# A change to a kernel

A Trainium2 kernel in Tile. Each change is traced through the code before it is run; then its result is given, and at the end why.

## The inputs

From the reference program:

~~~python
D_MODEL = 1024
BATCH = 1
SEQ = 1024
DEPTH = 2
N_BRANCH = 4
BRANCH_W = D_MODEL // 4
FOURIER_GROUPS = 4
FOURIER_GW = BRANCH_W // FOURIER_GROUPS
CONV_WIDTH = 31
CONV_PAD = CONV_WIDTH // 2
LN_EPS = 1e-5
HEAD_DIM = 64
HEADS_PER_GROUP = BRANCH_W // HEAD_DIM
DILATED_CFG = ((128, 1), (512, 4), (2048, 16))
N_ATT_GROUPS = len(DILATED_CFG)
ATT_QKV_W = N_ATT_GROUPS * HEADS_PER_GROUP * HEAD_DIM
ROPE_THETA = 10000.0
NEG_BIG = -1e30
POOL_SIZES = (2, 4, 8, 16)
POOL_GROUPS = len(POOL_SIZES)
POOL_GW = BRANCH_W // POOL_GROUPS
NORM_EPS = 1e-6
IN_A = BRANCH_W
IN_B = 2 * BRANCH_W
IN_C = 3 * ATT_QKV_W
IN_D = BRANCH_W
IN_VALUE = IN_A + IN_B + IN_C + IN_D
D_IN = IN_VALUE + N_BRANCH * BRANCH_W
SPLIT_POINTS = (IN_A, IN_A + IN_B, IN_A + IN_B + IN_C, IN_VALUE)
kernel_name = "hybrid_parallel_gated_mixer_encoder"
_drawn_inputs = setup_inputs
def setup_inputs(seed: int = 0) -> dict:
    key = jax.random.key(seed)
    ks = jax.random.split(key, 16)
    f32 = jnp.float32
    def nrm(k, shape, fan_in):
        return jax.random.normal(k, shape, f32) * (fan_in ** -0.5)
    return {
        "x": jax.random.normal(ks[0], (BATCH, SEQ, D_MODEL), f32),
        "norm_g": 1.0 + 0.05 * jax.random.normal(ks[1], (DEPTH, D_MODEL), f32),
        "w_in": nrm(ks[2], (DEPTH, D_MODEL, D_IN), D_MODEL),
        "w_fourier": nrm(ks[3], (DEPTH, BRANCH_W, BRANCH_W), BRANCH_W),
        "conv_w": nrm(ks[4], (DEPTH, CONV_WIDTH, BRANCH_W), CONV_WIDTH),
        "conv_b": 0.02 * jax.random.normal(ks[5], (DEPTH, BRANCH_W), f32),
        "conv_ln_g": 1.0 + 0.05 * jax.random.normal(ks[6], (DEPTH, BRANCH_W), f32),
        "conv_ln_b": 0.02 * jax.random.normal(ks[7], (DEPTH, BRANCH_W), f32),
        "w_pw": nrm(ks[8], (DEPTH, BRANCH_W, BRANCH_W), BRANCH_W),
        "w_pool": nrm(ks[9], (DEPTH, POOL_GROUPS, POOL_GW, POOL_GW), POOL_GW),
        "pool_scale": 1.0 + 0.1 * jax.random.normal(ks[10], (DEPTH, BRANCH_W), f32),
        "w_branch": nrm(ks[11], (DEPTH, N_BRANCH, BRANCH_W, D_MODEL), BRANCH_W),
        "w_gate": nrm(ks[12], (DEPTH, N_BRANCH, D_MODEL, D_MODEL), D_MODEL),
        "b_gate": 0.1 * jax.random.normal(ks[13], (DEPTH, N_BRANCH, D_MODEL), f32),
        "w_out": nrm(ks[14], (DEPTH, D_MODEL, D_MODEL), D_MODEL),
        "final_g": 1.0 + 0.05 * jax.random.normal(ks[15], (D_MODEL,), f32),
    }
def setup_inputs(seed=0):
    import zlib
    import numpy as np
    out = dict(_drawn_inputs(seed))
    spreads = {}
    factors = {'conv_b': 5.53, 'conv_ln_g': 3.534, 'conv_ln_b': 8.0, 'b_gate': 2.677}
    for name, (base, spread) in spreads.items():
        noise = np.random.default_rng([zlib.crc32(name.encode()), seed]).standard_normal(out[name].shape)
        drawn = base * np.exp(spread * noise) if base else spread * noise
        out[name] = __import__('jax').numpy.asarray(drawn.astype(out[name].dtype))
    for name, factor in factors.items():
        out[name] = (out[name] * factor).astype(out[name].dtype)
    return out
~~~

## The kernel

This version passes the check below. Parts that the changes do not touch are left out, as marked.

~~~python
from contextlib import ExitStack, contextmanager
import numpy as np
import concourse.bass as bass
import concourse.tile as tile
from concourse import mybir
from concourse._compat import with_exitstack
F32 = mybir.dt.float32
F32R = mybir.dt.float32r
AF = mybir.ActivationFunctionType
ALU = mybir.AluOpType
P = 128
S = 1024
H = 512
KC = 8
DEPTH = 2
TAPS = 31
NEG = -8e30
SLOTW = 1040
AHEAD = 300
MANUAL = False
LAG = 4
LAGT = 2
LATER = 1500
NH, NM, NA, NT = 16, 8, 11, 10
U_A, U_CA, U_CG, U_Q, U_K, U_V, U_D, U_GP = 0, 2, 4, 6, 12, 18, 24, 26
C_G, C_CW, C_CB, C_LG, C_LB, C_PS, C_BG, C_N = 0, 8, 70, 72, 74, 76, 78, 110
K_ID, K_M, K_M2, K_BC, K_BS, K_ED, K_IS, K_SG, K_O1, K_O2, K_N = (
    0, 128, 384, 512, 640, 768, 800, 802, 804, 806, 808)
class Net:
    def __init__(self, ctx, tc, a):
        self.tc, self.nc, self.a = tc, tc.nc, a
        pool = lambda name, bufs, **k: ctx.enter_context(tc.tile_pool(name=name, bufs=bufs, **k))
        self.cst = pool("cst", 1)
        self.wp = pool("wp", 3)
        self.sp = pool("sp", 1)
        self.tp = pool("tp", NT)
        self.sm = pool("sm", 4)
        self.ps = pool("ps", 4, space=bass.MemoryType.PSUM)
        self.dr = pool("dr", 1, space=bass.MemoryType.DRAM)
        self.lanes = {}
    def start(self, lane, gen):
        self.lanes.setdefault(lane, []).append(gen)
    def step(self, lane):
        q = self.lanes[lane]
        while q:
            try:
                next(q[0])
                return
            except StopIteration:
                q.pop(0)
    def tick(self):
        for lane in list(self.lanes):
            self.step(lane)
    def wait(self, n):
        for _ in range(n):
            yield
    def finish(self, lane):
        while self.lanes.get(lane):
            self.step(lane)
    def slot(self, name, dt=F32, w=S, tag="A"):
        shape, bufs = {"H": (S, NH), "M": (S, NM), "A": (SLOTW, NA)}[tag]
        return self.sp.tile([P, shape], dt, tag=tag, name=name, bufs=bufs)[:, :w]
    @contextmanager
    def later(self, n):
        self.tc.cur_priority += n
        yield
        self.tc.cur_priority -= n
    def half_pair(self, name, tag):
        t = self.slot(name, F32R, tag=tag)
        return t[:, 0:H], t[:, H:S]
    def t2(self, name, dt=F32):
        return self.tp.tile([P, H], dt, tag="t", name=name)
    def mm(self, name):
        return self.ps.tile([P, H], F32, tag="mm", name=name, bufs=3)
    def aux(self, name):
        return self.ps.tile([P, H], F32, tag="aux", name=name, bufs=5)
    def split(self, hi, lo, src):
        self.nc.scalar.activation(out=hi, in_=src, func=AF.Copy)
        self.nc.vector.tensor_tensor(out=lo, in0=src, in1=hi.bitcast(F32), op=ALU.subtract)
    def load_unit(self, src, kc=KC, n=P, tag="w", rb=2, b=3):
        raw = self.wp.tile([P, kc, n], F32, tag=tag + "r", name=tag + "r", bufs=rb)
        hi = self.wp.tile([P, kc, n], F32R, tag=tag + "h", name=tag + "h", bufs=b)
        lo = self.wp.tile([P, kc, n], F32R, tag=tag + "l", name=tag + "l", bufs=b)
        with self.tc.high_priority(offset=AHEAD):
            self.nc.sync.dma_start(out=raw, in_=src)
            self.split(hi, lo, raw)
        return hi, lo
    def passes(self, ps, pairs, main=False):
        n = len(pairs)
        for i, ((wh, wl), (xh, xl)) in enumerate(pairs):
            mm = self.nc.tensor.matmul
            mm(ps, wh, xh, start=(i == 0), stop=False)
            mm(ps, wh, xl, start=False, stop=False)
            mm(ps, wl, xh, start=False, stop=(i == n - 1))
            if main and i % 2 == 1:
                self.tick()
    def gemm(self, ps, w, x, hf, main=True):
        self.passes(ps, [((w[0][:, k], w[1][:, k]), xk[hf]) for k, xk in enumerate(x)], main)
    def setup(self):
        nc = self.nc
        self.c = self.cst.tile([P, K_N], F32, name="consts")
        c = self.c
        self.ident = c[:, K_ID:K_ID + P]
        self.mask = c[:, K_M:K_M + 256]
        self.mask2 = c[:, K_M2:K_M2 + P]
        self.sgn = c[:, K_SG:K_SG + 2].unsqueeze(1).to_broadcast([P, H // 4, 2])
        self.par = self.cst.tile([P, DEPTH, C_N], F32, name="params")
        self.fg = self.cst.tile([P, KC], F32, name="fg")
    def load_constants(self):
        dma = self.nc.sync.dma_start
        dma(out=self.c, in_=self.a["consts"])
        dma(out=self.par, in_=self.a["params"])
        dma(out=self.fg, in_=self.a["final_g"])
    def dram_scratch(self):
        self.x1 = self.dr.tile([KC, P, S], F32, name="x1")
    def p(self, l, col):
        return self.par[:, l, col:col + 1]
    def tok_stat(self, chunks, ones, name):
        ps = self.aux(name)
        for j in range(4):
            for i, ch in enumerate(chunks):
                self.nc.tensor.matmul(ps[:, 2 * j:2 * j + 2], ch[:, j * P:(j + 1) * P], ones,
                                      start=(i == 0), stop=(i == len(chunks) - 1))
        return ps[:, 0:8].rearrange("p (j t) -> p j t", t=2)[:, :, 0]
    def rstd(self, var, eps, name):
        nc = self.nc
        t = self.sm.tile([P, 4], F32, tag="r1", name="t_" + name)
        nc.vector.tensor_scalar(out=t, in0=var, scalar1=eps, scalar2=None, op0=ALU.add)
        s = self.sm.tile([P, 4], F32, tag="r2", name="s_" + name)
        nc.scalar.activation(out=s, in_=t, func=AF.Sqrt)
        y = self.sm.tile([P, 4], F32, tag="r3", name="y_" + name)
        nc.vector.reciprocal(out=y, in_=s)
        e = self.sm.tile([P, 4], F32, tag="r4", name="e_" + name)
# ... lines 134 to 137 left out
        return y
    def spread(self, st, name):
        ps = self.aux(name)
        for j in range(4):
            self.nc.tensor.transpose(ps[:, j * P:(j + 1) * P], st[:, j:j + 1].to_broadcast([P, P]), self.ident)
        return ps
    def sq_acc(self, acc, x, first):
        nc = self.nc
        if first:
            nc.scalar.activation(out=acc, in_=x, func=AF.Square)
        else:
            q = self.t2("sq")
            nc.scalar.activation(out=q, in_=x, func=AF.Square)
            nc.vector.tensor_tensor(out=acc, in0=acc, in1=q, op=ALU.add)
    def norm(self, acc, xs, gcol, emit, name):
        nc = self.nc
        yield from self.wait(2)
        var = self.tok_stat([acc], self.c[:, K_O1:K_O1 + 2], "v_" + name)
        y = self.rstd(var, 1e-6, name)
        yield from self.wait(3)
        r = self.spread(y, "r_" + name)
        for k in range(KC):
            t = self.t2("nt")
            nc.vector.scalar_tensor_tensor(out=t, in0=xs[k], scalar=gcol(k), in1=r, op0=ALU.mult, op1=ALU.mult)
            emit(k, t)
    def new_h(self):
        return [[None, None] for _ in range(KC)]
    def h_emit(self, h, hf):
        def emit(k, t):
            h[k][hf] = self.half_pair(f"h{k}_{hf}", "H")
            self.split(*h[k][hf], t)
        return emit
    def first_norm(self):
        nc = self.nc
        self.h = self.new_h()
        for hf in range(2):
            xs = []
            acc = self.t2("acc")
            for k in range(KC):
                if k % 2 == 0:
                    pair = self.slot(f"x0_{hf}_{k}", tag="M").rearrange("p (d t) -> p d t", d=2)
                x = pair[:, k % 2]
                with self.tc.high_priority(offset=10 * AHEAD * (1 - hf)):
                    nc.sync.dma_start(out=x, in_=self.a["xT"][k, :, hf * H:hf * H + H])
                self.sq_acc(acc, x, k == 0)
                xs.append(x)
            if hf == 0:
                with self.tc.high_priority(offset=9 * AHEAD):
                    self.load_constants()
            self.start("norm", self.norm(acc, xs, lambda k: self.p(0, C_G + k), self.h_emit(self.h, hf), f"n0_{hf}"))
            if hf == 0:
                self.finish("norm")
    def half_unit(self, w, hf, evac):
        ps = self.mm("z")
        self.gemm(ps, w, self.h, hf)
        evac(hf, ps)
    def in_unit(self, l, u, evac):
        w = self.load_unit(self.a["w_in"][l, u])
        for hf in range(2):
            self.half_unit(w, hf, evac)
    def first_units(self, l, units):
        ws = [self.load_unit(self.a["w_in"][l, u]) for u, _ in units]
        for hf in range(2):
            if hf == 1:
                self.finish("norm")
            for w, (_, evac) in zip(ws, units):
                self.half_unit(w, hf, evac)
    def perm_dst(self, ap, g, hf):
        if g == 0:
            return ap[:, hf * H:hf * H + H]
        r = 4 if g == 1 else 16
        n = H // r
        return ap.rearrange("p (r n) -> p r n", r=r)[:, :, hf * n:(hf + 1) * n]
    def perm_src(self, ap, g):
        if g == 0:
            return ap
        return ap.rearrange("p (n r) -> p r n", r=4 if g == 1 else 16)
    def rope_unit(self, l, u, g, cos, sin, name):
        nc = self.nc
        hi, lo = self.slot(name + "h", F32R), self.slot(name + "l", F32R)
        def evac(hf, ps):
            sl = slice(hf * H, hf * H + H)
            t, r = self.t2("rt"), self.t2("rot")
            nc.scalar.activation(out=t, in_=ps, func=AF.Copy)
            for b in (0, 64):
                nc.sync.dma_start(out=r[b:b + 32], in_=t[b + 32:b + 64])
                nc.sync.dma_start(out=r[b + 32:b + 64], in_=t[b:b + 32])
            nc.vector.tensor_tensor(out=t, in0=t, in1=cos[:, sl], op=ALU.mult)
            nc.vector.tensor_tensor(out=r, in0=r, in1=sin[:, sl], op=ALU.mult)
            nc.vector.tensor_tensor(out=r, in0=r, in1=t, op=ALU.add)
            self.split(self.perm_dst(hi, g, hf), self.perm_dst(lo, g, hf), self.perm_src(r, g))
        self.in_unit(l, u, evac)
        return hi, lo
    def v_unit(self, l, u, g):
        vt = self.slot("vt", tag="M")
        def evac(hf, ps):
            self.nc.scalar.activation(out=self.perm_dst(vt, g, hf), in_=self.perm_src(ps, g), func=AF.Copy)
        self.in_unit(l, u, evac)
        return vt
    def v_tiles(self, vt, g, where):
        nc = self.nc
        L = (1024, 256, 64)[g]
        full, edge = [], []
        if g == 2:
            full = [j * P for j in range(8)]
        else:
            for base in range(0, S, L):
                edge += [base, base + L - 64]
                full += list(range(base + 64, base + L - 64, P))
        for offs, rows, nm in ((full, P, "vf"), (edge, 64, "ve")):
            if not offs:
                continue
            hi, lo = self.slot(nm + "h", F32R, tag="M"), self.slot(nm + "l", F32R, tag="M")
            for b in range(0, len(offs), 4):
                part = offs[b:b + 4]
                ps = self.aux("vtr")
                for i, o in enumerate(part):
                    nc.tensor.transpose(ps[:rows, i * P:(i + 1) * P], vt[:, o:o + rows], self.ident)
                    cs = slice((b + i) * P, (b + i + 1) * P)
                    where[o] = (hi[:rows, cs], lo[:rows, cs], rows)
                cs = slice(b * P, (b + len(part)) * P)
                self.split(hi[:rows, cs], lo[:rows, cs], ps[:rows, :len(part) * P])
                yield
    def att_group(self, l, hp, g, cos, sin, done):
        q = self.rope_unit(l, U_Q + 2 * g + hp, g, cos, sin, "q")
        k = self.rope_unit(l, U_K + 2 * g + hp, g, cos, sin, "k")
        vt = self.v_unit(l, U_V + 2 * g + hp, g)
        self.start("att", self.att_tiles(l, hp, g, q, k, vt, done))
    def att_tiles(self, l, hp, g, q, k, vt, done):
        nc = self.nc
        v = {}
        yield
        yield from self.v_tiles(vt, g, v)
        o = self.slot(f"o{g}")
        st = self.sm.tile([P, 8, 4], F32, tag="st", name=f"st{g}", bufs=4)
        L = (1024, 256, 64)[g]
        def window(t):
            q0 = t * P
            if g == 2:
                return q0, [q0], self.mask2
            base = q0 // L * L
            a, b = max(base, q0 - 64), min(base + L, q0 + 192)
            m0 = a - (q0 - 64)
            return a, [a, q0 + 64], self.mask[:, m0:m0 + b - a]
        mm = nc.tensor.matmul
        def scores(t):
            s = [self.aux("s0"), self.aux("s1")]
            p = self.t2("p")
            a, _, mask = window(t)
            n = mask.shape[1]
            qs = slice(t * P, t * P + P)
            for u, (x, y) in enumerate(((0, 0), (0, 1), (1, 0))):
                for h in range(2):
                    r = slice(64 * h, 64 * h + 64)
                    mm(s[h][:, :n], q[x][r, qs], k[y][r, a:a + n], start=(u == 0), stop=(u == 2))
            nm = self.sm.tile([P, 2], F32, tag="nm", name="nm", bufs=4)
            for h in range(2):
                nc.vector.tensor_tensor_reduce(out=p[:, h * 256:h * 256 + n], in0=s[h][:, :n], in1=mask, scale=0.125,
                                               scalar=-3.0e38, op0=ALU.add, op1=ALU.max, accum_out=st[:, t, h:h + 1])
            nc.vector.tensor_scalar(out=nm, in0=st[:, t, 0:2], scalar1=-1.0, scalar2=None, op0=ALU.mult)
            for h in range(2):
                ph = p[:, h * 256:h * 256 + n]
                nc.scalar.activation(out=ph, in_=ph, func=AF.Exp, bias=nm[:, h:h + 1], accum_out=st[:, t, 2 + h:3 + h])
            return p
        def transposed(t, p):
            a, chunks, _ = window(t)
            pt = self.aux("pt")
            ph, pl = self.t2("ph", F32R), self.t2("pl", F32R)
            rows = [v[c][2] for c in chunks]
            for ci, c in enumerate(chunks):
                for h in range(2):
                    cs = slice(ci * 256 + h * P, ci * 256 + h * P + P)
                    off = h * 256 + c - a
                    nc.tensor.transpose(pt[:rows[ci], cs], p[:, off:off + rows[ci]], self.ident)
            if len(set(rows)) == 1:
                rs, w = rows[0], 256 * len(rows)
                self.split(ph[:rs, :w], pl[:rs, :w], pt[:rs, :w])
            else:
                for ci, rs in enumerate(rows):
                    cs = slice(ci * 256, ci * 256 + 256)
                    self.split(ph[:rs, cs], pl[:rs, cs], pt[:rs, cs])
            return ph, pl
        def weighted(t, ph, pl):
            q0 = t * P
            _, chunks, _ = window(t)
            pv = self.aux("pv")
            pairs = []
            for ci, c in enumerate(chunks):
                cs = slice(ci * 256, ci * 256 + 256)
                vh, vl, rs = v[c]
                pairs.append(((vh, vl), (ph[:rs, cs], pl[:rs, cs])))
            self.passes(pv[:, 0:256], pairs)
            for h in range(2):
                r = slice(64 * h, 64 * h + 64)
                src = pv[r, h * P:(h + 1) * P]
                if g == 0:
                    dst = o[r, q0:q0 + P]
                elif g == 1:
                    pos = q0 % L
                    dst = o[r].rearrange("p (n d) -> p d n", d=4)[:, q0 // L, pos:pos + P]
                else:
                    src = src.rearrange("p (d n) -> p d n", d=2)
                    dst = o[r].rearrange("p (n d) -> p d n", d=16)[:, 2 * t:2 * t + 2]
                nc.scalar.activation(out=dst, in_=src, func=AF.Copy)
        ps, pts = {}, {}
        for t in range(8 + LAG):
            if t < 8:
                ps[t] = scores(t)
            yield
            if t >= LAG:
                weighted(t - LAG, *pts.pop(t - LAG))
            if LAGT <= t < 8 + LAGT:
                pts[t - LAGT] = transposed(t - LAGT, ps.pop(t - LAGT))
            yield
        if g == 0:
            done.append((o, st))
            return
        sc = self.dr.tile([S, 4], F32, name=f"sc_{l}_{hp}_{g}")
        if g == 1:
            dst = sc.rearrange("(j p r) c -> p r j c", p=P, r=4)
            for r in range(4):
                nc.sync.dma_start(out=dst[:, r], in_=st[:, 2 * r:2 * r + 2])
        else:
            dst = sc.rearrange("(n t two) c -> two n t c", t=8, two=2)
            for two in range(2):
                nc.sync.dma_start(out=dst[two], in_=st[64 * two:64 * two + 64])
        nat = self.sm.tile([P, 8, 4], F32, tag="nat", name=f"nat{g}", bufs=4)
        nc.sync.dma_start(out=nat, in_=sc.rearrange("(t p) c -> p t c", p=P))
        done.append((o, nat))
    def att_mix(self, groups, out_to):
        nc = self.nc
        while len(groups) < 3:
            yield
        yield from self.wait(4)
        sm = lambda nm: self.sm.tile([P, 8, 2], F32, tag="x" + nm, name="x" + nm, bufs=2)
        ms = [st[:, :, 0:2] for _, st in groups]
        ds = [st[:, :, 2:4] for _, st in groups]
        m = sm("m")
        nc.vector.tensor_tensor(out=m, in0=ms[0], in1=ms[1], op=ALU.max)
        nc.vector.tensor_tensor(out=m, in0=m, in1=ms[2], op=ALU.max)
        es = []
        for g in range(3):
            e = sm(f"e{g}")
            nc.vector.tensor_tensor(out=e, in0=ms[g], in1=m, op=ALU.subtract)
            nc.scalar.activation(out=e, in_=e, func=AF.Exp)
            es.append(e)
        z, t = sm("z"), sm("t")
        nc.vector.tensor_tensor(out=z, in0=ds[0], in1=es[0], op=ALU.mult)
        for g in (1, 2):
            nc.vector.tensor_tensor(out=t, in0=ds[g], in1=es[g], op=ALU.mult)
            nc.vector.tensor_tensor(out=z, in0=z, in1=t, op=ALU.add)
        nc.vector.reciprocal(out=z, in_=z)
        for g in range(3):
            nc.vector.tensor_tensor(out=es[g], in0=es[g], in1=z, op=ALU.mult)
        out = groups[0][0]
        for hf in range(2):
            sl = slice(hf * H, hf * H + H)
            for g in range(3):
                f = self.t2("fx").rearrange("p (t h c) -> p t h c", t=4, h=2)
                nc.vector.tensor_copy(out=f, in_=es[g][:, 4 * hf:4 * hf + 4].unsqueeze(3).to_broadcast([P, 4, 2, 64]))
                yield from self.wait(2)
                ps = self.aux("fb")
                for j in range(4):
                    nc.tensor.transpose(ps[:, j * P:(j + 1) * P], f[:, j].rearrange("p h c -> p (h c)"), self.ident)
                og = groups[g][0][:, sl]
                nc.vector.tensor_tensor(out=og, in0=og, in1=ps, op=ALU.mult)
                if g:
                    nc.vector.tensor_tensor(out=out[:, sl], in0=out[:, sl], in1=og, op=ALU.add)
        out_to.append(out)
    def gate_evac(self, gp):
        nc = self.nc
        def evac(hf, ps):
            sl = slice(hf * H, hf * H + H)
            sg = self.t2("sg")
            nc.scalar.activation(out=sg, in_=ps, func=AF.Sigmoid)
            nc.vector.tensor_tensor(out=gp[:, sl], in0=ps, in1=sg, op=ALU.mult)
        return evac
    def gate_path(self, l, n, c):
        gp = self.slot(f"gp{n}{c}")
        self.in_unit(l, U_GP + 2 * n + c, self.gate_evac(gp))
        return gp
    def to_gated(self, ys):
        out = []
        for c in range(2):
            out.append([])
            for hf in range(2):
                g = self.half_pair("g", "A")
                self.split(*g, ys[c][:, hf * H:hf * H + H])
                out[c].append(g)
        return out
    def pool_evac(self, c, up):
        nc = self.nc
        nc.gpsimd.memset(up[:, 0:8], 0.0)
        nc.gpsimd.memset(up[:, 8 + S:SLOTW], 0.0)
        def evac(hf, ps):
            nc.scalar.activation(out=up[:, 8 + hf * H:8 + hf * H + H], in_=ps, func=AF.Copy)
            if hf == 1:
                self.pool_windows(c, up)
        return evac
    def pool_windows(self, c, up):
        nc = self.nc
        def add(src, d0, d1, lo, hi, r, nm):
            o = self.slot(nm, w=SLOTW)
            nc.vector.tensor_tensor(out=o[r, lo:hi], in0=src[r, lo + d0:hi + d0], in1=src[r, lo + d1:hi + d1], op=ALU.add)
            return o
        al, up_r = slice(0, P), slice(64, P)
        s2 = add(up, -1, 0, 1, 1039, al, "s2")
        if c == 0:
            fin = [(s2, slice(0, 64)), (add(s2, -1, 1, 2, 1038, up_r, "s4"), up_r)]
        else:
            s4 = add(s2, -1, 1, 2, 1038, al, "s4")
            s8 = add(s4, -2, 2, 4, 1036, al, "s8")
            fin = [(s8, slice(0, 64)), (add(s8, -4, 4, 8, 1032, up_r, "s16"), up_r)]
        for s, r in fin:
            for e, lo in ((0, 8), (8, S)):
                ed = self.c[r, K_ED + 16 * c + e:K_ED + 16 * c + e + 8]
                nc.vector.tensor_tensor(out=s[r, lo:lo + 8], in0=s[r, lo:lo + 8], in1=ed, op=ALU.mult)
            nc.vector.scalar_tensor_tensor(out=up[r, 8:8 + S], in0=s[r, 8:8 + S], scalar=self.c[r, K_IS + c:K_IS + c + 1],
                                           in1=up[r, 8:8 + S], op0=ALU.mult, op1=ALU.subtract)
    def pool_mix(self, l, ups, gps, park):
        nc = self.nc
        for c, up in enumerate(ups):
            w = self.load_unit(self.a["w_pool"][l, c:c + 1].rearrange("k p n -> p k n"), kc=1, tag="b", rb=2, b=3)
            for hf in range(2):
                sl = slice(hf * H, hf * H + H)
                x = self.t2("poh", F32R), self.t2("pol", F32R)
                self.split(*x, up[:, 8 + hf * H:8 + hf * H + H])
                yield from self.wait(2)
                ps = self.aux("ppy")
                self.passes(ps, [((w[0][:, 0], w[1][:, 0]), x)])
                t = self.t2("pg")
                nc.vector.scalar_tensor_tensor(out=t, in0=ps, scalar=self.p(l, C_PS + c), in1=gps[c][:, sl],
                                               op0=ALU.mult, op1=ALU.mult)
                nc.sync.dma_start(out=park[c, :, sl], in_=t)
    def pool(self, l):
        park = self.dr.tile([2, P, S], F32, name=f"park{l}")
        ups = [self.slot(f"up{c}", w=SLOTW) for c in range(2)]
        gps = [self.slot(f"gp3{c}") for c in range(2)]
        units = [(U_D + c, self.pool_evac(c, ups[c])) for c in range(2)]
        units += [(U_GP + 6 + c, self.gate_evac(gps[c])) for c in range(2)]
        self.first_units(l, units[:3])
        self.in_unit(l, *units[3])
        self.start("pool", self.pool_mix(l, ups, gps, park))
        return park
    def pool_gated(self, park):
        out = []
        for c in range(2):
            out.append([])
            for hf in range(2):
                t = self.t2("unpark")
                self.nc.sync.dma_start(out=t, in_=park[c, :, hf * H:hf * H + H])
                g = self.half_pair("g", "A")
                self.split(*g, t)
                out[c].append(g)
        return out
    def fourier_in(self, l, c):
        nc = self.nc
        uv = self.sm.tile([P, 2], F32, tag=f"uv{c}", name=f"uv{c}", bufs=2)
        held, out = [], []
        Q = H // 2
        def evac(hf, ps):
            held.append(ps)
            if hf == 0:
                return
            a = held[0]
            b = self.t2("ub")
            nc.scalar.activation(out=b, in_=ps, func=AF.Copy)
            for op in (ALU.add, ALU.subtract):
                u = self.t2("uf")
                nc.vector.tensor_tensor(out=u[:, 1:H], in0=a[:, 1:H], in1=b[:, H - 1:0:-1], op=op)
                f = self.t2("uff")
                for i, op2 in enumerate((op, ALU.subtract if op == ALU.add else ALU.add)):
                    nc.vector.tensor_tensor(out=f[:, i * Q + 1:i * Q + Q], in0=u[:, 1:Q], in1=u[:, H - 1:Q:-1], op=op2)
                    if op == ALU.add:
                        nc.vector.tensor_tensor(out=f[:, i * Q:i * Q + 1], in0=a[:, 0:1], in1=b[:, 0:1], op=op2)
                    else:
                        nc.scalar.activation(out=f[:, i * Q:i * Q + 1], in_=u[:, Q:Q + 1], func=AF.Copy)
                x = self.half_pair("ufs", "M")
                self.split(*x, f)
                out.append(x)
                if op == ALU.add:
                    j = self.t2("uj")
                    alt = lambda x: x.rearrange("p (a b) -> p a b", b=2)
                    nc.vector.tensor_tensor_reduce(out=alt(j[:, :Q]), in0=alt(f[:, :Q]), in1=self.sgn, scale=1.0,
                                                   scalar=0.0, op0=ALU.mult, op1=ALU.add, accum_out=uv[:, 1:2])
                    nc.vector.tensor_tensor(out=uv[:, 1:2], in0=uv[:, 1:2], in1=u[:, Q:Q + 1], op=ALU.add)
                    nc.scalar.activation(out=uv[:, 0:1], in_=u[:, Q:Q + 1], func=AF.Copy)
        self.in_unit(l, U_A + c, evac)
        return out + [uv]
    def fourier_pq(self, l, us, res):
        nc = self.nc
        wf = self.t2("wf").rearrange("p (c o) -> p c o", c=2)
        nc.sync.dma_start(out=wf, in_=self.a["w_fourier"][l])
        gc, gch, gcl = self.slot("gc"), self.slot("gch", F32R), self.slot("gcl", F32R)
        for c in range(2):
            ps = self.aux("gcp")
# ... lines 534 to 536 left out
        self.split(gch, gcl, gc)
        yield from self.wait(4)
        pq = []
        for j in range(4):
# ... lines 541 to 550 left out
            pq.append(x)
            yield from self.wait(2)
        ends = []
        for o in range(2):
# ... lines 555 to 557 left out
            e = self.sm.tile([P, 2], F32, tag="fe", name="fe", bufs=4)
# ... lines 559 to 561 left out
    def fourier_out(self, l, res, ys):
# ... lines 563 to 566 left out
        Q = H // 2
        for i in range(2):
            wh, wl = self.load_unit(self.a["dft"][i], kc=2, n=H, tag="w")
            for o in range(2):
                ps = self.aux("dft")
                cs = slice(i * 256 + o * P, i * 256 + o * P + P)
                for par in range(2):
                    ks = slice(par * Q, par * Q + Q)
                    self.passes(ps[:, ks], [((pq[2 * par + j][0][:, cs], pq[2 * par + j][1][:, cs]),
                                             (wh[:, j, ks], wl[:, j, ks])) for j in range(2)])
                yield from self.wait(3)
                if i == 0:
                    t = self.t2(f"ft{o}")
# ... lines 580 to 583 left out
                else:
# ... lines 585 to 594 left out
                    ys.append(y)
    def gate_later(self, ys, gps, out):
        while len(gps) < 2 or len(ys) < 2:
            yield
        for c in range(2):
            self.nc.vector.tensor_tensor(out=ys[c], in0=ys[c], in1=gps[c], op=ALU.mult)
        out.append(True)
    def conv_in(self, l, c):
        nc = self.nc
        u = self.slot(f"cu{c}")
        def ev_a(hf, ps):
            nc.scalar.activation(out=u[:, hf * H:hf * H + H], in_=ps, func=AF.Copy)
        self.in_unit(l, U_CA + c, ev_a)
        def ev_g(hf, ps):
            sl = slice(hf * H, hf * H + H)
            sg = self.t2("cg")
            nc.scalar.activation(out=sg, in_=ps, func=AF.Sigmoid)
            nc.vector.tensor_tensor(out=u[:, sl], in0=u[:, sl], in1=sg, op=ALU.mult)
        self.in_unit(l, U_CG + c, ev_g)
        return u
    def conv_taps(self, l, us):
        nc = self.nc
        ys = []
        for c, u in enumerate(us):
            y = self.slot(f"cy{c}")
            tap = lambda j: self.p(l, C_CW + c * TAPS + j)
            nc.vector.tensor_scalar(out=y, in0=u, scalar1=tap(15), scalar2=self.p(l, C_CB + c), op0=ALU.mult, op1=ALU.add)
            for j in range(TAPS):
                o = j - 15
                if o == 0:
                    continue
                a, b = max(0, -o), S - max(0, o)
                nc.vector.scalar_tensor_tensor(out=y[:, a:b], in0=u[:, a + o:b + o], scalar=tap(j), in1=y[:, a:b],
                                               op0=ALU.mult, op1=ALU.add)
            ys.append(y)
        return ys
    def conv_mix(self, l, ys, gps):
        nc = self.nc
        ones = self.c[:, K_O2:K_O2 + 2]
        ws = [self.load_unit(self.a["w_pw"][l, c], kc=2, tag="b", rb=2, b=3) for c in range(2)]
        for hf in range(2):
            sl = slice(hf * H, hf * H + H)
            su = self.t2("csu")
            nc.vector.tensor_tensor(out=su, in0=ys[0][:, sl], in1=ys[1][:, sl], op=ALU.add)
            yield from self.wait(2)
            mb = self.aux("cmb")
            nc.tensor.matmul(mb, ones[:, 0:1].to_broadcast([P, P]), su, start=True, stop=True)
            sq = []
            for c in range(2):
                nc.vector.tensor_tensor(out=ys[c][:, sl], in0=ys[c][:, sl], in1=mb, op=ALU.subtract)
                q = self.t2(f"csq{c}")
                nc.scalar.activation(out=q, in_=ys[c][:, sl], func=AF.Square)
                sq.append(q)
            nc.vector.tensor_tensor(out=sq[0], in0=sq[0], in1=sq[1], op=ALU.add)
            yield from self.wait(3)
            var = self.tok_stat([sq[0]], ones, "cva")
            rs = self.rstd(var, 1e-5, "c")
            yield from self.wait(4)
            r = self.spread(rs, "crb")
            x = []
            for c in range(2):
                yc = ys[c][:, sl]
                nc.vector.tensor_tensor(out=yc, in0=yc, in1=r, op=ALU.mult)
                sg = self.t2("csg")
                nc.scalar.activation(out=sg, in_=yc, func=AF.Sigmoid, scale=self.p(l, C_LG + c), bias=self.p(l, C_LB + c))
                nc.scalar.activation(out=yc, in_=yc, func=AF.Identity, scale=self.p(l, C_LG + c), bias=self.p(l, C_LB + c))
                nc.vector.tensor_tensor(out=yc, in0=yc, in1=sg, op=ALU.mult)
                xc = self.t2("csh", F32R), self.t2("csl", F32R)
                self.split(*xc, yc)
                x.append({hf: xc})
            yield from self.wait(6)
            for c in range(2):
                ps = self.aux("cp")
                self.gemm(ps, ws[c], x, hf, main=False)
                nc.vector.tensor_tensor(out=ys[c][:, sl], in0=ps, in1=gps[c][:, sl], op=ALU.mult)
    def merge(self, l, n, gated, first):
        nc = self.nc
        for d in range(KC):
            w = self.load_unit(self.a["w_gate"][l, n, d])
            wb = self.load_unit(self.a["w_branch"][l, n, d], kc=2, tag="b", rb=2, b=3)
            if first and d % 2 == 0:
                pair = [self.slot(f"macc{d}_{hf}", tag="M") for hf in range(2)]
            if first:
                self.macc.append([t[:, (d % 2) * H:(d % 2) * H + H] for t in pair])
            for hf in range(2):
                pg = self.mm("pg")
                self.gemm(pg, w, self.h, hf)
                py = self.mm("py")
                self.gemm(py, wb, gated, hf, main=False)
                sg = self.t2("msg")
                nc.scalar.activation(out=sg, in_=pg, func=AF.Sigmoid, bias=self.p(l, C_BG + 8 * n + d))
                acc = self.macc[d][hf]
                if first:
                    nc.vector.tensor_tensor(out=acc, in0=py, in1=sg, op=ALU.mult)
                else:
                    nc.vector.tensor_tensor(out=sg, in0=py, in1=sg, op=ALU.mult)
                    nc.vector.tensor_tensor(out=acc, in0=acc, in1=sg, op=ALU.add)
    def out_proj(self, l):
        nc = self.nc
        last = l == DEPTH - 1
        xin = self.a["xT"] if l == 0 else self.x1
        if not last:
            self.h = self.new_h()
        for hf in range(2):
            sl = slice(hf * H, hf * H + H)
            xs = []
            m = []
            for k in range(KC):
                m.append({hf: self.half_pair(f"m{k}", "A")})
                self.split(*m[k][hf], self.macc[k][hf])
            acc = self.t2("acc")
            for d in range(KC):
                w = self.load_unit(self.a["w_out"][l, d])
                ps = self.mm("op")
                self.gemm(ps, w, m, hf)
                xr = self.t2("xr")
                nc.sync.dma_start(out=xr, in_=xin[d, :, sl])
                if d % 2 == 0:
                    pair = self.slot(f"xn{d}", tag="M").rearrange("p (d t) -> p d t", d=2)
                x = pair[:, d % 2]
                nc.vector.tensor_tensor(out=x, in0=ps, in1=xr, op=ALU.add)
                if not last:
                    nc.sync.dma_start(out=self.x1[d, :, sl], in_=x)
                self.sq_acc(acc, x, d == 0)
                xs.append(x)
            if last:
                def emit(k, t, sl=sl):
                    nc.sync.dma_start(out=self.a["out"][k, :, sl], in_=t)
                self.start("norm", self.norm(acc, xs, lambda k: self.fg[:, k:k + 1], emit, f"f{hf}"))
            else:
                self.start("norm", self.norm(acc, xs, lambda k: self.p(l + 1, C_G + k), self.h_emit(self.h, hf), f"n{l}_{hf}"))
        if last:
            self.finish("norm")
    def layer(self, l):
        nc = self.nc
        park = self.pool(l)
        cos, sin = self.slot("cos", tag="M"), self.slot("sin", tag="M")
        nc.sync.dma_start(out=cos, in_=self.a["rope"][0])
        nc.sync.dma_start(out=sin, in_=self.a["rope"][1])
        att = []
        for hp in range(2):
            done = []
            for g in range(3):
                self.att_group(l, hp, g, cos, sin, done)
            self.start("mix", self.att_mix(done, att))
        uf = [self.fourier_in(l, c) for c in range(2)]
        cu = [self.conv_in(l, 0)]
        res, fy = [], []
        self.start("fou", self.fourier_pq(l, uf, res))
        self.start("fou", self.fourier_out(l, res, fy))
        cu.append(self.conv_in(l, 1))
        with self.later(LATER):
            cy = self.conv_taps(l, cu)
        gps = {0: [], 2: []}
        self.start("mix", self.gate_later(att, gps[2], []))
        self.start("fou", self.gate_later(fy, gps[0], []))
        for n in (2, 0):
            for c in range(2):
                gps[n].append(self.gate_path(l, n, c))
        for lane in ("att", "mix", "fou"):
            self.finish(lane)
        self.macc = []
        self.merge(l, 0, self.to_gated(fy), True)
        cgp = [self.gate_path(l, 1, c) for c in range(2)]
        self.merge(l, 3, self.pool_gated(park), False)
        self.start("conv", self.conv_mix(l, cy, cgp))
        self.merge(l, 2, self.to_gated(att), False)
        self.finish("conv")
        self.merge(l, 1, self.to_gated(cy), False)
        self.out_proj(l)
@with_exitstack
def mixer_encoder(ctx: ExitStack, tc: tile.TileContext, a):
    if MANUAL:
        ctx.enter_context(tc.manual_schedule(engines={mybir.EngineType.PE}))
    net = Net(ctx, tc, a)
    net.setup()
    net.dram_scratch()
    net.first_norm()
    for l in range(DEPTH):
        net.layer(l)
def _constants():
    f = np.float32
    c = np.zeros((P, K_N), f)
    c[:, K_ID:K_ID + P] = np.eye(P, dtype=f)
    p, i = np.arange(P)[:, None], np.arange(256)[None, :]
    c[:, K_M:K_M + 256] = np.where((i >= p) & (i <= p + P), 0.0, NEG)
    c[:, K_M2:K_M2 + P] = np.where(p // 64 == np.arange(P)[None, :] // 64, 0.0, NEG)
    j = np.arange(64)
    ang = 2.0 * np.pi * ((j[:, None] * j[None, :]) % 64) / 64.0
    for col, fn in ((K_BC, np.cos), (K_BS, np.sin)):
        for b in (0, 64):
            c[b:b + 64, col + b:col + b + 64] = fn(ang) / 256.0
    pos = np.concatenate([np.arange(8), np.arange(S - 8, S)])
    for ch in range(2):
        for half in range(2):
            size = 2 ** (1 + 2 * ch + half)
            lo = np.clip(pos - size // 2, 0, S - 1)
            hi = np.clip(pos + size - 1 - size // 2, 0, S - 1)
            c[64 * half:64 * half + 64, K_ED + 16 * ch:K_ED + 16 * ch + 16] = size / (hi - lo + 1).astype(np.float64)
            c[64 * half:64 * half + 64, K_IS + ch] = 1.0 / size
    c[:, K_SG] = 1.0
# ... lines 796 to 798 left out
    inv = f(1.0) / np.power(f(10000.0), np.arange(0, 64, 2, dtype=f) / f(64.0)).astype(f)
    a = (np.arange(S, dtype=f)[:, None] * inv[None, :]).astype(f)
    cos, sin = np.cos(a).T.astype(f), np.sin(a).T.astype(f)
    rope = np.stack([np.concatenate([cos] * 4, 0), np.concatenate([-sin, sin, -sin, sin], 0)]).astype(f)
    n, k = np.arange(256)[:, None], np.arange(256)[None, :]
    th = 2.0 * np.pi / S
    ns = np.where(n == 0, 256, n)
# ... lines 806 to 809 left out
def _layout(x, norm_g, w_in, w_fourier, conv_w, conv_b, conv_ln_g, conv_ln_b, w_pw,
            w_pool, pool_scale, w_branch, w_gate, b_gate, w_out, final_g):
    D = DEPTH
# ... lines 813 to 838 left out
def kernel(**inputs):
# ... lines 840 to 844 left out
    for name, v in sent.items():
        arrays[f"in_{name}_dram"] = v
        args[name] = nc.dram_tensor(f"in_{name}_dram", v.shape, mybir.dt.from_np(v.dtype), kind="ExternalInput").ap()
    args["out"] = nc.dram_tensor("out_0_dram", (KC, P, S), F32, kind="ExternalOutput").ap()
# ... lines 849 to 854 left out
~~~

## The check

Each version is built for the chip and then run in the instruction-level simulator with its race detector on. The run must end, and the outputs must be finite and agree with the reference within bounds. A version can fail by a data race, a semaphore race, a deadlock, NaN or inf, wrong values, a read of memory that it has not written, or a refusal by the build. The simulator fills memory that was never written with NaN and refuses most reads of bytes that still belong to an earlier tile. Tile gives a tile its slot at its first write; tiles of one tag take their slots in the order in which the code first writes them, while other ready work may be reordered; a deadlock over slots is found when the kernel is built.

## Change 1, to the kernel above

~~~diff
--- before.py
+++ after.py
@@ -16,10 +16,10 @@
 TAPS = 31
 NEG = -8e30
 SLOTW = 1040
-AHEAD = 300
+AHEAD = 200
 MANUAL = False
-LAG = 4
-LAGT = 2
+LAG = 5
+LAGT = 3
 LATER = 1500
 NH, NM, NA, NT = 16, 8, 11, 10
 U_A, U_CA, U_CG, U_Q, U_K, U_V, U_D, U_GP = 0, 2, 4, 6, 12, 18, 24, 26
@@ -212,9 +212,12 @@
         if g == 0:
             return ap
         return ap.rearrange("p (n r) -> p r n", r=4 if g == 1 else 16)
-    def rope_unit(self, l, u, g, cos, sin, name):
-        nc = self.nc
-        hi, lo = self.slot(name + "h", F32R), self.slot(name + "l", F32R)
+    def rope_unit(self, l, u, g, cos, sin, q):
+        nc = self.nc
+        name = "q" if q else "k"
+        xa, xb = self.slot(name + "a", F32R), self.slot(name + "b", F32R)
+        xl = self.slot("ql", F32R) if q else None
+        top, bot = slice(0, 64), slice(64, P)
         def evac(hf, ps):
             sl = slice(hf * H, hf * H + H)
             t, r = self.t2("rt"), self.t2("rot")
@@ -225,9 +228,16 @@
             nc.vector.tensor_tensor(out=t, in0=t, in1=cos[:, sl], op=ALU.mult)
             nc.vector.tensor_tensor(out=r, in0=r, in1=sin[:, sl], op=ALU.mult)
             nc.vector.tensor_tensor(out=r, in0=r, in1=t, op=ALU.add)
-            self.split(self.perm_dst(hi, g, hf), self.perm_dst(lo, g, hf), self.perm_src(r, g))
+            dst = lambda x, rows: self.perm_dst(x, g, hf)[rows]
+            src = lambda rows: self.perm_src(r, g)[rows]
+            for x, own, other in ((xa, top, bot), (xb, bot, top)):
+                nc.scalar.activation(out=dst(x, own), in_=src(own), func=AF.Copy)
+                if q:
+                    nc.scalar.activation(out=dst(x, other), in_=src(own), func=AF.Copy)
+                nc.vector.tensor_tensor(out=dst(xl, own) if q else dst(x, other), in0=src(own),
+                                        in1=dst(x, own).bitcast(F32), op=ALU.subtract)
         self.in_unit(l, u, evac)
-        return hi, lo
+        return (xa, xb, xl) if q else (xa, xb)
     def v_unit(self, l, u, g):
         vt = self.slot("vt", tag="M")
         def evac(hf, ps):
@@ -259,8 +269,8 @@
                 self.split(hi[:rows, cs], lo[:rows, cs], ps[:rows, :len(part) * P])
                 yield
     def att_group(self, l, hp, g, cos, sin, done):
-        q = self.rope_unit(l, U_Q + 2 * g + hp, g, cos, sin, "q")
-        k = self.rope_unit(l, U_K + 2 * g + hp, g, cos, sin, "k")
+        q = self.rope_unit(l, U_Q + 2 * g + hp, g, cos, sin, True)
+        k = self.rope_unit(l, U_K + 2 * g + hp, g, cos, sin, False)
         vt = self.v_unit(l, U_V + 2 * g + hp, g)
         self.start("att", self.att_tiles(l, hp, g, q, k, vt, done))
     def att_tiles(self, l, hp, g, q, k, vt, done):
@@ -280,19 +290,27 @@
             m0 = a - (q0 - 64)
             return a, [a, q0 + 64], self.mask[:, m0:m0 + b - a]
         mm = nc.tensor.matmul
-        def scores(t):
-            s = [self.aux("s0"), self.aux("s1")]
+        def products(t):
+            b = [self.aux("s0"), self.aux("s1")]
+            s = {}
+            for i in range(2):
+                a, _, mask = window(t + i)
+                n = mask.shape[1]
+                s[i] = [x[:, 256 * i:256 * i + n] for x in b]
+                qs = slice((t + i) * P, (t + i) * P + P)
+                for h in range(2):
+                    mm(s[i][h], q[h][:, qs], k[h][:, a:a + n], start=True, stop=False)
+                for h in range(2):
+                    r = slice(64 * h, 64 * h + 64)
+                    mm(s[i][h], q[2][r, qs], k[h][r, a:a + n], start=False, stop=True)
+            return s
+        def scores(t, s):
             p = self.t2("p")
             a, _, mask = window(t)
             n = mask.shape[1]
-            qs = slice(t * P, t * P + P)
-            for u, (x, y) in enumerate(((0, 0), (0, 1), (1, 0))):
-                for h in range(2):
-                    r = slice(64 * h, 64 * h + 64)
-                    mm(s[h][:, :n], q[x][r, qs], k[y][r, a:a + n], start=(u == 0), stop=(u == 2))
             nm = self.sm.tile([P, 2], F32, tag="nm", name="nm", bufs=4)
             for h in range(2):
-                nc.vector.tensor_tensor_reduce(out=p[:, h * 256:h * 256 + n], in0=s[h][:, :n], in1=mask, scale=0.125,
+                nc.vector.tensor_tensor_reduce(out=p[:, h * 256:h * 256 + n], in0=s[h], in1=mask, scale=0.125,
                                                scalar=-3.0e38, op0=ALU.add, op1=ALU.max, accum_out=st[:, t, h:h + 1])
             nc.vector.tensor_scalar(out=nm, in0=st[:, t, 0:2], scalar1=-1.0, scalar2=None, op0=ALU.mult)
             for h in range(2):
@@ -341,16 +359,20 @@
                 nc.scalar.activation(out=dst, in_=src, func=AF.Copy)
         ps, pts = {}, {}
         for t in range(8 + LAG):
-            if t < 8:
-                ps[t] = scores(t)
+            if t < 8 and t % 2 == 0:
+                s = products(t)
+                for i in range(2):
+                    ps[t + i] = scores(t + i, s[i])
             yield
             if t >= LAG:
                 weighted(t - LAG, *pts.pop(t - LAG))
             if LAGT <= t < 8 + LAGT:
                 pts[t - LAGT] = transposed(t - LAGT, ps.pop(t - LAGT))
             yield
+        od = self.dr.tile([P, S], F32, name=f"od_{l}_{hp}_{g}")
+        nc.sync.dma_start(out=od, in_=o)
         if g == 0:
-            done.append((o, st))
+            done.append((od, st))
             return
         sc = self.dr.tile([S, 4], F32, name=f"sc_{l}_{hp}_{g}")
         if g == 1:
@@ -363,8 +385,8 @@
                 nc.sync.dma_start(out=dst[two], in_=st[64 * two:64 * two + 64])
         nat = self.sm.tile([P, 8, 4], F32, tag="nat", name=f"nat{g}", bufs=4)
         nc.sync.dma_start(out=nat, in_=sc.rearrange("(t p) c -> p t c", p=P))
-        done.append((o, nat))
-    def att_mix(self, groups, out_to):
+        done.append((od, nat))
+    def att_mix(self, groups, park):
         nc = self.nc
         while len(groups) < 3:
             yield
@@ -389,21 +411,24 @@
         nc.vector.reciprocal(out=z, in_=z)
         for g in range(3):
             nc.vector.tensor_tensor(out=es[g], in0=es[g], in1=z, op=ALU.mult)
-        out = groups[0][0]
         for hf in range(2):
             sl = slice(hf * H, hf * H + H)
+            out = None
             for g in range(3):
                 f = self.t2("fx").rearrange("p (t h c) -> p t h c", t=4, h=2)
                 nc.vector.tensor_copy(out=f, in_=es[g][:, 4 * hf:4 * hf + 4].unsqueeze(3).to_broadcast([P, 4, 2, 64]))
-                yield from self.wait(2)
+                og = self.t2("og")
+                nc.sync.dma_start(out=og, in_=groups[g][0][:, sl])
+                yield from self.wait(4)
                 ps = self.aux("fb")
                 for j in range(4):
                     nc.tensor.transpose(ps[:, j * P:(j + 1) * P], f[:, j].rearrange("p h c -> p (h c)"), self.ident)
-                og = groups[g][0][:, sl]
                 nc.vector.tensor_tensor(out=og, in0=og, in1=ps, op=ALU.mult)
                 if g:
-                    nc.vector.tensor_tensor(out=out[:, sl], in0=out[:, sl], in1=og, op=ALU.add)
-        out_to.append(out)
+                    nc.vector.tensor_tensor(out=out, in0=out, in1=og, op=ALU.add)
+                else:
+                    out = og
+            nc.sync.dma_start(out=park[:, sl], in_=out)
     def gate_evac(self, gp):
         nc = self.nc
         def evac(hf, ps):
@@ -479,13 +504,16 @@
         self.in_unit(l, *units[3])
         self.start("pool", self.pool_mix(l, ups, gps, park))
         return park
-    def pool_gated(self, park):
+    def parked(self, park, gps=None):
         out = []
         for c in range(2):
             out.append([])
             for hf in range(2):
+                sl = slice(hf * H, hf * H + H)
                 t = self.t2("unpark")
-                self.nc.sync.dma_start(out=t, in_=park[c, :, hf * H:hf * H + H])
+                self.nc.sync.dma_start(out=t, in_=park[c, :, sl])
+                if gps:
+                    self.nc.vector.tensor_tensor(out=t, in0=t, in1=gps[c][:, sl], op=ALU.mult)
                 g = self.half_pair("g", "A")
                 self.split(*g, t)
                 out[c].append(g)
@@ -731,12 +759,12 @@
         cos, sin = self.slot("cos", tag="M"), self.slot("sin", tag="M")
         nc.sync.dma_start(out=cos, in_=self.a["rope"][0])
         nc.sync.dma_start(out=sin, in_=self.a["rope"][1])
-        att = []
+        att = self.dr.tile([2, P, S], F32, name=f"att{l}")
         for hp in range(2):
             done = []
             for g in range(3):
                 self.att_group(l, hp, g, cos, sin, done)
-            self.start("mix", self.att_mix(done, att))
+            self.start("mix", self.att_mix(done, att[hp]))
         uf = [self.fourier_in(l, c) for c in range(2)]
         cu = [self.conv_in(l, 0)]
         res, fy = [], []
@@ -746,7 +774,6 @@
         with self.later(LATER):
             cy = self.conv_taps(l, cu)
         gps = {0: [], 2: []}
-        self.start("mix", self.gate_later(att, gps[2], []))
         self.start("fou", self.gate_later(fy, gps[0], []))
         for n in (2, 0):
             for c in range(2):
@@ -756,9 +783,9 @@
         self.macc = []
         self.merge(l, 0, self.to_gated(fy), True)
         cgp = [self.gate_path(l, 1, c) for c in range(2)]
-        self.merge(l, 3, self.pool_gated(park), False)
+        self.merge(l, 3, self.parked(park), False)
         self.start("conv", self.conv_mix(l, cy, cgp))
-        self.merge(l, 2, self.to_gated(att), False)
+        self.merge(l, 2, self.parked(att, gps[2]), False)
         self.finish("conv")
         self.merge(l, 1, self.to_gated(cy), False)
         self.out_proj(l)
~~~

### Trace

1. Hunks in order.
- Constants: `AHEAD` 200 (priority only), `LAG` 5, `LAGT` 3; these lengthen the lives of tag "t" tiles.
- `rope_unit`: q takes three "A" slots (`xa`, `xb`, `xl`), k takes two; the new evacuation writes by partition halves 0:64 and 64:128.
- `att_group`: passes a bool.
- `products`/`scores`: two "aux" PSUM tiles now hold two query tiles each, in columns 0:n and 256:256+n; four matmuls per query tile.
- Loop: scores are issued in pairs; `o` goes to DRAM tile `od`.
- `att_mix`: loads `og` ("t") from `od`, stores to DRAM `park`.
- `parked`: optional gate multiply; `att` becomes DRAM [2,128,1024]; one `gate_later` is removed.

2. Contents after `rope_unit`. Head 0 sits on rows 0:64, head 1 on rows 64:128.
- `xa` (q): top = q0 hi, bottom = q0 hi through `out=dst(x, other), in_=src(own)`. `xb`: both halves q1 hi. `xl`: top q0 lo, bottom q1 lo.
- k: `xa` top k0 hi, bottom k0 lo; `xb` bottom k1 hi, top k1 lo.
Both `hf` trips fill all 1024 columns on all 128 rows of each slot, so nothing is read unwritten.

3. Does the sum match? The first matmul contracts 128 rows: for h=0, q0hi·k0hi + q0hi·k0lo; for h=1, q1hi·k1lo + q1hi·k1hi. The second uses `q[2][r]` and `k[h][r]`, with r the head's own rows, where k holds hi: qlo·khi. These are the three terms of the old `((0, 0), (0, 1), (1, 0))`.

4. Operand legality of the partition shift. The ScalarE copy reads from partition 0 and writes from 64, or the reverse. The VectorE subtract has `in0=src(own)` and `in1=dst(x, own)`, both starting on the same partition; only the k output starts on the other half. The Trainium skill, "VectorE: DVE Perf Modes", says the back end compares the start partitions of the SBUF inputs, and its hang clause needs two inputs in different quadrants; neither applies. On a 64-partition output offset for ScalarE the Trainium skill does not say. This stays an open risk of refusal.

5. PSUM written-bits in `products`. Bank b[0] holds only head 0, b[1] only head 1. Order per bank: i=0 `start=True` on columns 0:n, i=0 `start=False, stop=True`, then i=1 `start=True` on 256:256+n, then its accumulate. The Trainium skill, "PSUM — Partial Sum Buffer", states that a first matmul clears the bits of the whole bank but not the data, and that matmuls complete in program order. Group i=0 is closed before i=1 starts, so its sums stay readable. Widths: g=0, t=0 gives a=0, b=192, n=192; t=3 gives a=320, b=576, n=256; t=7 gives a=832, b=1024, n=192. 256+256=512 columns fit the bank. The two row-tile matmuls (rows 0:64 and 64:128) go to different banks.

6. "aux" slots (5). `products` takes two, freed by four reduces that need p tiles. `pt` is freed by its split, `pv` by ScalarE copies into `o`. The pressure therefore moves to tag "t", 10 slots.

7. Tag "t" by hand, in code order. `transposed(t-3)` frees p and makes ph, pl; `weighted(t-5)` frees ph, pl.
- t=0: p0,p1 (2). t=2: p0..p3 (4). t=3: ph0,pl0 written after the transposes of p0; (5).
- t=4: p4,p5 added (7); transposed(1): p2..p5, pair0, pair1 (8).
- t=5: weighted(0) frees pair0; transposed(2): p3,p4,p5, pair1, pair2 (7).
- t=6: p6,p7 added: p3..p7 plus two pairs (9), held across the first `yield`. Then weighted(1), transposed(3): p4..p7, pair2, pair3 (8).
- t=7: (7); t=8 onward falls: 6, 5, 4.
The old loop peaked at p(t-2..t) plus two pairs, 7, which left three.

8. What is traced in that `yield`? `tick()` runs from `passes` with `main=True`, four times per half, eight per unit. The `att_tiles` generator needs about 1 + 3 (v_tiles, g=0: two full parts, one edge part) + 26 steps, 30 in all, against 24 ticks per group. Group (0,0) starts after its v unit. Step 1 is the first yield, steps 2 to 4 v_tiles, step 5 is t=0's first yield; t's first yield is step 5+2t. So t=4 first yield is step 13, t=4 second is step 14, t=5 are 15 and 16, t=6 first is step 17.
Evacuations of the next group come after ticks 4, 8 (q), 12, 16 (k), 20, 24 (v, no "t" tiles). After tick 12: state after t=3, 5 held. After tick 16: state after t=5, 7 held; `rt`, `rot` make 9. Step 17 then needs 9 with `rt`, `rot` released, and their readers were all traced earlier. This group fits.

9. Group (0,1) begins where (0,0) ends. Step 30 is t=12's second yield; tick 31 finishes it and gives step 1 of g=1. v_tiles for g=1: 4 full, 8 edge, three yields again. So its step s falls on tick 30+s; step 17 is tick 47, step 18 tick 48, inside the v unit of g=2 (41 to 48). Evacuations with rope at ticks 28 to 40 meet steps up to 10: at most 4 held.
Group (0,2): starts at tick 61; two yields in v_tiles, so t's first yield is step 4+2t, tick 64+2t; t=6 is tick 76. Ticks 73 to 80 are the q unit of hp=1, g=1, and its hf=0 evacuation comes right after tick 76.

10. That point. Held: p3..p7, ph1, pl1, ph2, pl2, nine tiles. The mix lane for hp=0 is still in `while len(groups) < 3`, holding nothing. The evacuation writes `rt` first (`out=t, in_=ps`), slot ten. The DMA `out=r[b:b + 32]` then needs an eleventh slot for `rot`. `rt` is released only after `in1=t` in the add into `r`, so it cannot give way. A slot could come from pair1 through weighted(1), traced in tick 77: it needs only an "aux" slot and TensorE, and ready work may be reordered. Does it get `pv`? Earlier "aux" tiles: s0, s1 of products(6) are freed once p6, p7 are written, pt2 and pv0 are freed by earlier work. `pv` for weighted(1) is next in tag order and gets a slot; its matmuls read ph1, pl1, which release. `rot` is then served. Step 9's collision closes through reordering, with no cycle.

11. Overlap with the mix lane. Group (0,2) ends at tick 89 to 90; mix holds `fx`, `og`, and `out` (up to 3, plus a new pair) from about tick 94. Group (1,0) starts at tick 90, step 17 at tick 106, with mix running to about 118. Nine plus three is twelve. At p6: 7 + 3 held fill all ten. Release needs either weighted(1), whose `pv` follows s0, s1 in tag order with three slots left, or the mix's `fb` transposes, then its multiply. Both need only "aux" slots. `pv` frees two "t" tiles, p6 and p7 proceed. Next ph3, pl3 need `pt3` and further frees: p3 goes after its transposes, `fx` and `og` after `fb`, pair2 after `pv`. Progress exists, with thin margin.

12. Tag "A" (11): two groups hold 5+5 plus `o`, with the pool's `up`/`gp` released by `pool_mix`, which needs only "t", "b" and "aux". Group g+2's q slots await group g's products, which depend on nothing later. `o` of group g+1 is traced after group g ends. For lagging groups, the k of group g+2 is traced before `o` of g+1: 5 + 5 + 1 = 11 once group g is free. It just fits.

13. DRAM: `od` is written whole from `o` before `done.append`; `att[hp]` gets both halves by the end of `finish("mix")`; `parked` applies `gps[2][c]` once, replacing the removed gate. The omitted lines are not touched.

14. Forecast. No certain fault appears. The riskiest access is the second `start=True` into a shared bank, closed by the `stop=True` matmul of i=0 issued before it. The residual risks, in rank: a slot deadlock on "t" or "A" at exact capacity, then refusal of the partition-shifted copy. A pass is expected.

Verdict before the run: it passes the check (chance of passing: 57 in 100).

### Result

The version passed the check.

## Why change 1 passed

A near version failed with a data race:

~~~text
PsumBankConflict: PSUM bank conflict (core 0): PE WRITE(s_925) and the earlier PE WRITE(s_925) both use PSUM bank 4, partitions 0-31, and nothing orders them: the earlier instruction is PE instruction #405 and engine PE is only synchronized with PE instructions through #364. PSUM collision: two Tensor Engine matmuls from different row tiles (stationary operands at SBUF partitions 0 and 64, tiling mode 64x128) write the same PSUM bank quadrant (partitions 0-127 and 0-127) without ordering. The PE array runs different row tiles of one tiling mode concurrently; on trn2 this is NRT error 1004 (PSUM_COLLISION) at 4 or more fp32 columns per matmul and silently wrong sums at 1-2 columns.
[cut]
~~~

From that version to this one (the hunks that bear on the fault; 3 others are left out):

~~~diff
--- before.py
+++ after.py
@@ -291,15 +291,22 @@
             return a, [a, q0 + 64], self.mask[:, m0:m0 + b - a]
         mm = nc.tensor.matmul
-        def scores(t):
-            ps = self.aux("s")
+        def products(t):
+            b = [self.aux("s0"), self.aux("s1")]
+            s = {}
+            for i in range(2):
+                a, _, mask = window(t + i)
+                n = mask.shape[1]
+                s[i] = [x[:, 256 * i:256 * i + n] for x in b]
+                qs = slice((t + i) * P, (t + i) * P + P)
+                for h in range(2):
+                    mm(s[i][h], q[h][:, qs], k[h][:, a:a + n], start=True, stop=False)
+                for h in range(2):
+                    r = slice(64 * h, 64 * h + 64)
+                    mm(s[i][h], q[2][r, qs], k[h][r, a:a + n], start=False, stop=True)
+            return s
+        def scores(t, s):
             p = self.t2("p")
             a, _, mask = window(t)
             n = mask.shape[1]
-            qs = slice(t * P, t * P + P)
-            s = [ps[:, 256 * h:256 * h + n] for h in range(2)]
-            for h in range(2):
-                r = slice(64 * h, 64 * h + 64)
-                mm(s[h], q[h][:, qs], k[h][:, a:a + n], start=True, stop=False)
-                mm(s[h], q[2][r, qs], k[h][r, a:a + n], start=False, stop=True)
             nm = self.sm.tile([P, 2], F32, tag="nm", name="nm", bufs=4)
             for h in range(2):
~~~

The riskiest place is the correction matmul `mm(s[i][h], q[2][r, qs], k[h][r, a:a + n], start=False, stop=True)`. It contracts 64 rows, with its stationary operand at partition 0 for head 0 and at partition 64 for head 1. The Trainium skill, "PSUM — Partial Sum Buffer", states that different row tiles may not write one bank at the same time and that software must keep them apart. The message states the same rule.

The near version took one tile, `ps = self.aux("s")`, and divided it by head with `ps[:, 256 * h:256 * h + n]`. Both row tiles therefore wrote one bank, in different columns. The message names the tile `s_925`, stationary partitions 0 and 64 and mode 64x128. The two `q[2][r, qs]` matmuls are the only 64-row writers of that tile, so they are the pair.

The line that holds is `b = [self.aux("s0"), self.aux("s1")]`, with `x[:, 256 * i:256 * i + n]`. The bank follows the head, as in the original kernel, and the columns follow the query tile. Besides the 128-row matmuls, each bank sees one 64-row tile only.

Sharing a bank between query tiles is safe because the `stop=True` matmul of i=0 precedes the `start=True` of i=1, which clears bits and not data. Behaviour on a chip: not run.

The trace in hindsight. Step 5 decided it: one bank per head, so the row tiles write different banks. Step 14 ranked the second `start=True` as riskiest; the near run points at the row tiles.

Step 12 is false: "5 + 5 + 1 = 11 ... It just fits". The q slots of group (1,2) are written after tick 100, `o` of (1,0) at tick 105, and (1,0) is read until tick 106: 5+5+3+1 = 14 in code order. Reordering `products(6)` likely frees them.

Step 11 omitted `rt` and `rot` after tick 104: 8+3+2 = 13.

The result settles the slot deadlocks and step 4's partition-shifted copy for build and simulator. No step rested on left-out lines.

To carry over. When matmul outputs are packed into fewer PSUM tiles, list the start partition of each stationary operand with fewer than 128 rows, and check that different row tiles of one tiling mode never write one PSUM bank quadrant unordered. Disjoint columns do not separate them.
